# A change to a kernel

A Trainium2 kernel in raw Bass for eight cores. Each change is traced through the code before it is run; then its result is given, and at the end why.

## The reference

~~~python
import jax, jax.numpy as jnp
from jax import lax
import numpy as np
D_MODEL = 1024
BATCH = 8
SEQ = 2048
DEPTH = 1
DEC_BATCH = 128
DEC_SEQ = 1
PAST_LEN = 16384
PAGE_SIZE = 128
N_META = 16
POOL_WINDOWS = (2, 4, 8, 16)
N_POOL_GROUPS = len(POOL_WINDOWS)
POOL_WIDTH = D_MODEL // 2
POOL_GC = POOL_WIDTH // N_POOL_GROUPS
POOL_OUT_GC = D_MODEL // N_POOL_GROUPS
POOL_BUF = max(POOL_WINDOWS) - 1
CONV_WIDTH = D_MODEL // 2
CONV_W = 3
D_FF = 2816
EPS = 1e-6
IN_SIZES = (POOL_WIDTH, CONV_WIDTH, CONV_WIDTH, CONV_WIDTH, D_MODEL, D_MODEL)
IN_SPLITS = tuple(int(s) for s in np.cumsum(IN_SIZES)[:-1])
IN_TOTAL = int(sum(IN_SIZES))
kernel_name = "pool_shortconv_gated_hybrid_step"
def rmsnorm(x, g):
    xf = x.astype(jnp.float32)
    y = xf * lax.rsqrt(jnp.mean(xf * xf, axis=-1, keepdims=True) + EPS)
    return (y * g.astype(jnp.float32)).astype(x.dtype)
def causal_dwconv(x, buf, w):
    T = x.shape[1]
    xp = jnp.concatenate([buf.astype(x.dtype), x], axis=1)
    y = xp[:, 0:T] * w[0]
    for k in range(1, CONV_W):
        y = y + xp[:, k:k + T] * w[k]
    return y, xp[:, T:]
def multiscale_pool(u, buf, pos0, w_pool, scale):
    B, T, _ = u.shape
    up = jnp.concatenate([buf.astype(u.dtype), u], axis=1)
    cs = jnp.cumsum(up.astype(jnp.float32), axis=1)
    cs = jnp.pad(cs, ((0, 0), (1, 0), (0, 0)))
    hi = cs[:, POOL_BUF + 1:POOL_BUF + 1 + T]
    pos = (pos0 + jnp.arange(T)).astype(jnp.int32)
    uf = u.astype(jnp.float32)
    outs = []
    for g, w in enumerate(POOL_WINDOWS):
        sl = slice(g * POOL_GC, (g + 1) * POOL_GC)
        lo = cs[:, POOL_BUF + 1 - w:POOL_BUF + 1 - w + T, sl]
        cnt = jnp.minimum(w, pos + 1).astype(jnp.float32)[None, :, None]
        outs.append((hi[..., sl] - lo) / cnt - uf[..., sl])
    pooled = jnp.stack(outs, axis=2).astype(u.dtype)
    mixed = jnp.einsum('btgc,gco->btgo', pooled, w_pool).reshape(B, T, D_MODEL)
    return mixed * scale, up[:, T:]
def trunk_layer(x, pos0, buf_pool, buf_conv, buf_ffn, w_in, w_pool, pool_scale, w_conv,
                w_conv_out, w_o, w_up, w_ffn_conv, w_down, g_pre_mix, g_post_mix,
                g_pre_ffn, g_post_ffn):
    h = rmsnorm(x, g_pre_mix)
    z = h @ w_in
    u, v, bg, cg, ga, gb = jnp.split(z, IN_SPLITS, axis=-1)
    a, new_pool = multiscale_pool(u, buf_pool, pos0, w_pool, pool_scale)
    cv, new_conv = causal_dwconv(cg * v, buf_conv, w_conv)
    b = (bg * cv) @ w_conv_out
    merged = jax.nn.sigmoid(ga) * a + jax.nn.sigmoid(gb) * b
    x = x + rmsnorm(merged @ w_o, g_post_mix)
    h = rmsnorm(x, g_pre_ffn)
    upc, new_ffn = causal_dwconv(h @ w_up, buf_ffn, w_ffn_conv)
    gate, val = jnp.split(upc, 2, axis=-1)
    y = (jax.nn.silu(gate) * val) @ w_down
    x = x + rmsnorm(y, g_post_ffn)
    return x, new_pool, new_conv, new_ffn
def setup_inputs(seed: int = 0) -> dict:
    key = jax.random.key(seed)
    ks = jax.random.split(key, 20)
    f32 = jnp.float32
    nrm = lambda k, shape, s: jax.random.normal(k, shape, f32) * s
    return {
        "x_prompt": nrm(ks[0], (BATCH, SEQ, D_MODEL), 1.0),
        "x_sample": nrm(ks[1], (DEC_BATCH, DEC_SEQ, D_MODEL), 1.0),
        "state_pool": nrm(ks[2], (DEPTH, DEC_BATCH, POOL_BUF, POOL_WIDTH), 1.0),
        "state_conv": nrm(ks[3], (DEPTH, DEC_BATCH, CONV_W - 1, CONV_WIDTH), 1.0),
        "state_ffn": nrm(ks[4], (DEPTH, DEC_BATCH, CONV_W - 1, 2 * D_FF), 1.0),
        "meta_tokens": nrm(ks[5], (N_META, D_MODEL), 1.0),
        "w_in": nrm(ks[6], (DEPTH, D_MODEL, IN_TOTAL), D_MODEL ** -0.5),
        "w_pool": nrm(ks[7], (DEPTH, N_POOL_GROUPS, POOL_GC, POOL_OUT_GC), POOL_GC ** -0.5),
        "pool_scale": 1.0 + nrm(ks[8], (DEPTH, D_MODEL), 0.05),
        "w_conv": nrm(ks[9], (DEPTH, CONV_W, CONV_WIDTH), CONV_W ** -0.5),
        "w_conv_out": nrm(ks[10], (DEPTH, CONV_WIDTH, D_MODEL), CONV_WIDTH ** -0.5),
        "w_o": nrm(ks[11], (DEPTH, D_MODEL, D_MODEL), D_MODEL ** -0.5),
        "w_up": nrm(ks[12], (DEPTH, D_MODEL, 2 * D_FF), D_MODEL ** -0.5),
        "w_ffn_conv": nrm(ks[13], (DEPTH, CONV_W, 2 * D_FF), CONV_W ** -0.5),
        "w_down": nrm(ks[14], (DEPTH, D_FF, D_MODEL), D_FF ** -0.5),
        "g_pre_mix": 1.0 + nrm(ks[15], (DEPTH, D_MODEL), 0.05),
        "g_post_mix": 1.0 + nrm(ks[16], (DEPTH, D_MODEL), 0.05),
        "g_pre_ffn": 1.0 + nrm(ks[17], (DEPTH, D_MODEL), 0.05),
        "g_post_ffn": 1.0 + nrm(ks[18], (DEPTH, D_MODEL), 0.05),
    }
def reference(x_prompt, x_sample, state_pool, state_conv, state_ffn, meta_tokens, w_in, w_pool,
              pool_scale, w_conv, w_conv_out, w_o, w_up, w_ffn_conv, w_down, g_pre_mix,
              g_post_mix, g_pre_ffn, g_post_ffn):
    meta = jnp.broadcast_to(meta_tokens.astype(x_prompt.dtype)[None], (BATCH, N_META, D_MODEL))
    xp = jnp.concatenate([meta, x_prompt], axis=1)
    xs = x_sample
    zp_pool = jnp.zeros((BATCH, POOL_BUF, POOL_WIDTH), xp.dtype)
    zp_conv = jnp.zeros((BATCH, CONV_W - 1, CONV_WIDTH), xp.dtype)
    zp_ffn = jnp.zeros((BATCH, CONV_W - 1, 2 * D_FF), xp.dtype)
    pp, pc, pf, sp, sc, sf = [], [], [], [], [], []
    for l in range(DEPTH):
        params = (w_in[l], w_pool[l], pool_scale[l], w_conv[l], w_conv_out[l], w_o[l], w_up[l],
                  w_ffn_conv[l], w_down[l], g_pre_mix[l], g_post_mix[l], g_pre_ffn[l],
                  g_post_ffn[l])
        xp, np_, nc_, nf_ = trunk_layer(xp, 0, zp_pool, zp_conv, zp_ffn, *params)
        pp.append(np_); pc.append(nc_); pf.append(nf_)
        xs, ns_p, ns_c, ns_f = trunk_layer(xs, PAST_LEN, state_pool[l], state_conv[l],
                                           state_ffn[l], *params)
        sp.append(ns_p); sc.append(ns_c); sf.append(ns_f)
    y_prompt = xp[:, N_META:]
    y_sample = xs
    return (y_prompt, y_sample, jnp.stack(pp), jnp.stack(pc), jnp.stack(pf),
            jnp.stack(sp), jnp.stack(sc), jnp.stack(sf))
~~~

## The kernel

This version passes the check below. Parts that the changes do not touch are left out, as marked.

~~~python
import numpy as np
import concourse.bass as bass
import concourse.mybir as mybir
from concourse.bass_utils import run_bass_kernel_spmd
F32 = mybir.dt.float32
BF16 = mybir.dt.bfloat16
F32R = mybir.dt.float32r
AF = mybir.ActivationFunctionType
ALU = mybir.AluOpType
AX = mybir.AxisListType
NCORES = 8
NS = 16
D = 1024
KC = 8
# ... lines 15 to 19 left out
TA = (512, 392, 392, 392, 392)
OA = (0, 512, 904, 1296, 1688)
NTA = 5
NMX = 512
NA = 392
# ... lines 25 to 28 left out
NB = 464
FH = FC // 2
HW = FH * 128
JORD = [j for i in range(FH) for j in (i, FH + i)]
NBL = TB_N[-1]
T0B = 16
LO = T0B - 2
LOP = LO - 2
SBW = 52568
GR = 4
C_G1, C_G2, C_G3, C_G4, C_PS = 0, 8, 16, 24, 32
C_WC = 40
# ... lines 41 to 50 stand in the diff
SWITCH = 2600.0
DMAEARLY = 40000.0
class _Op:
    __slots__ = ("idx", "eng", "fn", "dma", "deps", "sig", "sem", "val", "dur", "byts", "pri",
                 "start", "end", "succ", "nd", "tab", "flt", "off")
class Sched:
    ENGS = ("pe", "act", "dve", "pool", "sp")
    def __init__(self):
        self.ops = []
        self.last_w = {}
        self.readers = {}
    def add(self, eng, fn, r=(), w=(), dma=False, dur=0.0, byts=0, pri=0, tab=None, after=(), flt=False):
        op = _Op()
        op.idx = len(self.ops)
        op.eng, op.fn, op.dma, op.dur, op.byts = eng, fn, dma, dur, byts
        op.pri, op.off = 0.0, pri
        op.sig, op.sem, op.val, op.tab, op.flt = False, None, 0, tab, flt
        raw, oth = set(), set()
        lw, rd = self.last_w, self.readers
        rt, wt = self._tok(r), self._tok(w)
        for t in rt:
            if t in lw:
                raw.add(lw[t])
            if isinstance(t, tuple) and t[0] == "ps":
                oth.update(x for x in rd.get(t, ()) if self.ops[x].eng != eng)
        for t in wt:
            if t in lw:
                oth.add(lw[t])
            oth.update(rd.get(t, ()))
        for t in rt:
            rd.setdefault(t, set()).add(op.idx)
        for t in wt:
            lw[t] = op.idx
            rd[t] = set()
        deps = set(raw)
        deps.update(x.idx for x in after if x is not None)
        for d in oth:
            dop = self.ops[d]
            if dop.eng == eng and eng == "pe":
                continue
            deps.add(d)
        deps.discard(op.idx)
        op.deps = deps
        self.ops.append(op)
        return op
    @staticmethod
    def _tok(xs):
        out = []
        for x in xs:
            if isinstance(x, tuple) and x and x[0] == "sb":
                out.extend(range(x[1] // GR, (x[1] + x[2] + GR - 1) // GR))
            else:
                out.append(x)
        return out
    def order(self):
# ... lines 106 to 109 left out
        for op in ops:
            for d in op.deps:
                ops[d].succ.append(op)
        at, t = {}, 0.0
        for op in ops:
            if op.eng == "pe" and not op.flt:
                at[op.idx] = t
                t += op.dur
        for op in reversed(ops):
            op.pri = at.get(op.idx, t + 1e5)
            for x in op.succ:
                op.pri = min(op.pri, x.pri - 100.0)
            if op.idx not in at:
                op.pri -= op.byts / 300.0 + 3000.0 if op.dma else 1.5 * op.dur
# ... lines 124 to 134 left out
        for op in ops:
            ready[op.idx] = 0.0
            if op.nd == 0:
                avail[op.eng].append(op)
        left = len(ops)
        while left:
            best = None
            for e in self.ENGS:
                a = avail[e]
                if e == "pe":
# ... lines 145 to 148 left out
                    if li < len(pe_flt) and not pe_flt[li].nd and (fi == len(pe_fix) or pe_flt[li].idx < pe_fix[fi].idx):
                        f = pe_flt[li]
                        sf = max(free[e], ready[f.idx])
                        if c is None or ready[f.idx] + max(1000.0, min(f.flt, f.pri - s - 4000.0)) <= s or sf <= s - 200.0:
# ... lines 153 to 155 left out
                else:
# ... lines 157 to 159 left out
                    c = min((x for x in a if ready[x.idx] <= s), key=lambda x: x.pri + x.off + (SWITCH if x.tab not in (None, tab) else 0.0) - (DMAEARLY if x.dma and e == "pool" else 0.0))
                    if c.tab not in (None, tab):
                        near = [x for x in a if x.tab == tab and ready[x.idx] <= s + 400.0]
                        if near:
                            c = min(near, key=lambda x: x.pri + x.off)
# ... lines 165 to 175 left out
            seqs[e].append(op)
            op.start = s
            if op.dma:
                s = max(s, ends[e].pop(0))
# ... lines 180 to 186 left out
                ends[e].append(op.end)
            elif e == "pe":
                if s - free[e] > 3400.0:
                    cold = s + 3500.0
                d = op.dur * (2.0 if s < cold else 1.0)
                free[e] = s + d
                op.end = free[e] + 165.0
            else:
# ... lines 195 to 197 left out
                op.end = s + op.dur
                free[e] = op.end + (30.0 if e == "pool" else -85.0)
            for x in op.succ:
# ... lines 201 to 208 left out
                if x.nd == 0:
                    avail[x.eng].append(x)
        self.seqs = seqs
        self.model_end = max(op.end for op in ops)
    def finalize(self, nc, stack, n_sp=14, n_pool=16):
# ... lines 214 to 218 left out
        for q in ("sp", "pool"):
            n, prev, uses = 0, {}, {}
            for op in self.seqs[q]:
# ... lines 222 to 225 left out
                uses[k] = uses.get(k, 0) + 1
# ... lines 227 to 240 left out
    def emit(self, eng, e):
        known = {}
        ops = self.ops
        for op in self.seqs[eng]:
# ... lines 245 to 250 left out
            for k, (s, v, _) in sorted(need.items(), key=lambda x: x[1][2]):
                if known.get(k, 0) >= v:
                    continue
                e.wait_ge(s, v)
                known[k] = v
            if op.fn is None:
                continue
            ins = op.fn(e)
            if op.sig:
                ins.then_inc(op.sem, 16 if op.dma else 1)
def build_nc():
    from contextlib import ExitStack
    nc = bass.Bass("TRN2", target_bir_lowering=False)
    def din(name, shape):
# ... lines 265 to 271 stand in the diff
    w_o = din("w_o", [8, 128, KC * 128])
    w_up = din("w_up", [44, 128, KC * 128])
    w_dn = din("w_dn", [8, 128, FC * 128])
    cst = din("cst", [128, 256])
    st_pool_d = din("st_pool", [128, 4, 15 * NS])
    st_conv_d = din("st_conv", [128, 4 * 2 * NS])
    st_ffn_d = din("st_ffn", [128, 44 * 2 * NS])
    g4_d = din("g4", [128, D])
    yT = dout("yT", [128, KC, NTOK - NBL])
    y_last = dout("y_last", [NBL, D])
    o_small = dout("o_small", [128, 196])
    o_ffn_tail = dout("o_ffn_tail", [128, 44 * 18])
    o_pool_sa = dout("o_pool_sa", [128, 4, 14 * NS])
# ... lines 285 to 288 left out
    xtok = nc.dram_tensor("xtok", [NBL, D], F32).ap()
# ... lines 290 to 292 left out
    big = stack.enter_context(nc.sbuf_tensor("big", [128, SBW], F32))
    f32r = stack.enter_context(nc.sbuf_tensor("f32r", [128, 128 + NMX], F32R))
    ps = stack.enter_context(nc.psum_tensor("ps", [128, 4096], F32))
    class Buf:
        def __init__(self, off, n, width, bf16=False):
# ... lines 298 to 303 left out
            flat = big[:, off:off + self.words]
            if bf16:
                flat = flat.bitcast(BF16)
            self.flat = flat
            self.ap = flat.rearrange("p (c n) -> p c n", c=n)
        def t(self, c0=0, n=None):
            n = self.n - c0 if n is None else n
            return ("sb", self.off + c0 * self.cw, n * self.cw)
# ... lines 312 to 321 left out
    ONESB = com(1, 128, True)
    ONES = ONESB.ap[:, 0, :]
# ... lines 324 to 328 left out
    W_IN = wa(32, KC * 128, True)
    W_POOL = wa(8, 128, True)
    W_CO = wa(8, 4 * 128, True)
    W_O = wa(8, KC * 128, True)
    A0 = wa.o
    def per_tile(n, bf16, offs):
        return [Buf(o, n, TA[t], bf16) for t, o in enumerate(offs)]
# ... lines 336 to 343 left out
    UW, PW = NMX + 16, NMX + 8
    U = al(4, UW)
# ... lines 346 to 357 left out
    X = per_tile(KC, False, [o_x, W_O.off] + [o_cv + 5 * NA + 32] * 3)
    R = per_tile(KC, False, [o_r] + [X[2].end] * 4)
    XSQ2 = per_tile(KC, True, [o_sq2] + [R[1].end] * 4)
    H2S = [XSQ2[0]] + per_tile(KC, True, [o_h2s] * NTA)[1:4] + [XSQ2[4]]
    MERGED = per_tile(KC, True, [o_merged] * NTA)
    RAW = [MERGED[0], Buf(o_gt, KC, NA, True)]
    PS = [(1, 0), (1, 2)] + [(0, None)] * 3
    H = per_tile(KC, True, [o_h1 if t % 2 else o_h0 for t in range(NTA)])
    GT = per_tile(4, False, [o_gt] * NTA)
    POOLED = per_tile(4, True, [POOLB.off, o_h2s] + [POOLB.off] * 3)
    BGCV = per_tile(4, True, [BGCVB.off, POOLED[1].end] + [BGCVB.off] * 3)
    CV = [Buf(o_cv, 2, NMX), Buf(o_r, 3, NA)] + [Buf(o_cv, 3, NA)] * 3
    PT = [Buf(o_pt, 2, UW), Buf(CV[1].end, 2, NA + 16)] + [Buf(CV[2].end, 2, NA + 16)] * 3
    assert PT[2].end <= X[2].off and BGCV[1].end <= U.off and PT[1].end <= R[0].end
# ... lines 372 to 377 left out
        def t(self, i):
            return self.b[i].t()
# ... lines 380 to 382 left out
    W_UP = Blocks([W0 + BW * i for i in range(16)] + [U.off + BW * i for i in range(NMID)] +
                  [W0 + BW * (16 + i) for i in range(16)])
    assert U.off + BW * NMID <= F_END
    DW = FC * 64
    ring = Alloc(W_POOL.off)
    W_DN = [ring(1, FC * 128, True) for _ in range(4)]
# ... lines 389 to 398 left out
    TB.append(bl(2, NB))
    g0 = bl(FC, TB_N[0], True)
    assert h2a.off >= GT[4].end and g0.end <= U.off, (h2a.off, g0.end)
    bl = Alloc(U.off + BW * NMID)
# ... lines 403 to 450 left out
    RING = [(t, p, md) for t in range(1, NTB - 1) for p, md in STEPS if t < NTB - 2 or p in WSRC]
# ... lines 452 to 460 left out
    def sw_load(s):
        if s >= len(RING):
            return
        _, p, md = RING[s]
# ... lines 465 to 473 left out
    def bank(b, n, lo=0):
        return ps[:, b * 512 + lo:b * 512 + n]
    S = Sched()
    bank_rr = [0]
    SB = 7
    def next_bank():
        b = bank_rr[0]
        bank_rr[0] = (b + 1) % 7
        return b
# ... lines 483 to 499 left out
    def sp_dma(out, in_, r, w, byts, pri=0, after=()):
        return S.add("sp", lambda e: e.dma_start(out=out, in_=in_), r, w, dma=True, byts=byts, pri=pri, after=after)
# ... lines 502 to 508 left out
    def wload(buf, src, m, after=()):
        rows, per = buf.n // src.shape[0], src.shape[2]
        return pool_dma(buf.flat[:, m * per:(m + 1) * per], src[m], [], [buf.t(m * rows, rows)], 128 * per * 4, mx=2048,
                        after=after)
# ... lines 513 to 518 left out
    def load_x(t, parts, after=()):
        st, N = 4 // parts, TA[t]
        return [sp_dma(X[t].flat[:, q * st * 2 * N:(q + 1) * st * 2 * N].rearrange("p (c n) -> p c n", c=st),
                       xT[t][q * st:(q + 1) * st].rearrange("c p n -> p c n"),
                       [], [X[t].t(2 * q * st, 2 * st)], 128 * 2 * st * N * 4, after=after) for q in range(parts)]
# ... lines 524 to 528 left out
    def tree(sq, n, w=4):
        while w > 1:
# ... lines 531 to 535 left out
    def sums(sq, n, lo=0, flt=2500.0):
# ... lines 537 to 548 left out
    def rstd(sq, i, sq2, n, lo=0, flt=2500.0):
        tree(sq, n)
        sums(sq, n, lo, flt=flt)
        ln_exp(i, n, lo=lo, sq=sq2)
    def prenorm_sq(t, q):
        sq = H[t]
        N = TA[t]
        act(lambda e: e.activation(out=sq.ap[:, 2 * q:2 * q + 2, 0:N], in_=X[t].ap[:, 2 * q:2 * q + 2, :], func=AF.Square),
            [X[t].t(2 * q, 2)], [sq.t(2 * q, 2)], 2 * N)
    def prenorm(t):
        for q in range(4):
            prenorm_sq(t, q)
        rstd(H[t], *(PS[t] if t > 1 else PS[t][::-1]), TA[t])
        for k in range(KC):
            prenorm_h(t, k)
    def prenorm_h(t, k):
        hb = H[t]
        dve(lambda e: e.scalar_tensor_tensor(out=hb.ap[:, k, :], in0=X[t].ap[:, k, :], scalar=cc(C_G1 + k),
                                             in1=SD.ap[:, PS[t][0], 0:TA[t]], op0=ALU.mult, op1=ALU.mult),
            [X[t].t(k, 1), SD.t(PS[t][0], 1), KCST], [hb.t(k, 1)], TA[t], stt=True)
    def lo_of(t, lo):
        return lo if t == 0 else 0
    def win_group(t, jj, b, lo, hb, k0=0, k1=KC):
        N = TA[t]
        wb = W_IN.ap[:, jj, :].rearrange("p (k c) -> p k c", k=KC)
        pe([(bank(b, N, lo), wb[:, k, :], hb.ap[:, k, lo:N]) for k in range(k0, k1)], [W_IN.t(jj, 1), hb.t(k0, k1 - k0)],
           [("ps", b)], N - lo, start=k0 == 0, stop=k1 == KC)
    cv_rr = [0] * NTA
    cv_of = {}
    def conv_c(t, c):
        last = t == NTA - 1
        N, lo = TA[t], lo_of(t, LO)
        cb = CV[t]
        s = cv_rr[t] % cb.n
        cv_rr[t] += 1
        cv_of[(t, c)] = s
        cv = cb.ap[:, s, lo:N]
        p = P.ap[:, c, :]
        T = cb.t(s, 1)
        act(lambda e: e.activation(out=cv, in_=p[:, 2 + lo:2 + N], func=AF.Copy, scale=cc(C_WC + c)),
            [P.t(c, 1), KCST], [T], N, ap=1)
        for k in (1, 2):
            dve(lambda e, k=k: e.scalar_tensor_tensor(out=cv, in0=p[:, 2 + k + lo:2 + k + N], scalar=cc(C_WC + 4 * k + c),
                                                      in1=cv, op0=ALU.mult, op1=ALU.add),
                [P.t(c, 1), T, KCST], [T], N, stt=True)
        if last:
            cs = cb.ap[:, s, SCA:NA]
            sc = ST_CONV.ap[:, c, :].rearrange("p (r s) -> p r s", r=2)
            dve(lambda e: e.tensor_scalar(out=cs, in0=sc[:, 0, :], scalar1=cc(C_WC + c), scalar2=None, op0=ALU.mult),
                [ST_CONV.t(), KCST, T], [T], NS)
            dve(lambda e: e.scalar_tensor_tensor(out=cs, in0=sc[:, 1, :], scalar=cc(C_WC + 4 + c), in1=cs,
                                                 op0=ALU.mult, op1=ALU.add), [ST_CONV.t(), KCST, T], [T], NS)
            dve(lambda e: e.scalar_tensor_tensor(out=cs, in0=p[:, 4 + SCA:4 + NA], scalar=cc(C_WC + 8 + c), in1=cs,
                                                 op0=ALU.mult, op1=ALU.add), [P.t(c, 1), KCST, T], [T], NS)
        else:
            act(lambda e: e.activation(out=p[:, 2:4], in_=p[:, N + 2:N + 4], func=AF.Copy), [P.t(c, 1)], [P.t(c, 1)], 2)
    def pool_c(t, c):
        last = t == NTA - 1
        N, lo = TA[t], lo_of(t, LO)
        w = WINS[c]
        W = N + 16
        u = U.ap[:, c, :]
        pt = PT[t]
        cur, ct = u, U.t(c, 1)
        s, at = 1, 1
        i = 0
        while s < w:
# ... lines 616 to 623 left out
        dve(lambda e: e.scalar_tensor_tensor(out=po[:, lo:N], in0=cur[:, 16 + lo:W], scalar=1.0 / w, in1=u[:, 16 + lo:W],
                                             op0=ALU.mult, op1=ALU.subtract), [ct, U.t(c, 1)], [pd.t(c, 1)], N, stt=True)
        tm = RED.ap[:, c, :]
        if t == 0 and w > LO:
# ... lines 628 to 630 left out
            dve(lambda e: e.tensor_tensor(out=po[:, lo:16], in0=tm[:, lo:16], in1=u[:, 16 + lo:32], op=ALU.subtract),
                [RED.t(c, 1), U.t(c, 1), pd.t(c, 1)], [pd.t(c, 1)], NS)
        if last:
            dve(lambda e: e.tensor_tensor(out=tm, in0=tm, in1=u[:, 16 + SCA:W], op=ALU.add),
                [RED.t(c, 1), U.t(c, 1)], [RED.t(c, 1)], NS)
            dve(lambda e: e.scalar_tensor_tensor(out=po[:, SCA:NA], in0=tm, scalar=1.0 / w, in1=u[:, 16 + SCA:W],
                                                 op0=ALU.mult, op1=ALU.subtract),
                [RED.t(c, 1), U.t(c, 1), pd.t(c, 1)], [pd.t(c, 1)], NS)
        else:
            act(lambda e: e.activation(out=u[:, 1:16], in_=u[:, N + 1:W], func=AF.Copy), [U.t(c, 1)], [U.t(c, 1)], 15)
    def load_states():
        sp_dma(ST_POOL.flat.rearrange("p (c n) -> p c n", c=4), st_pool_d, [], [ST_POOL.t()], 128 * 960 * 4,
               after=[wo[7]])
        sp_dma(ST_CONV.flat, st_conv_d, [], [ST_CONV.t()], 128 * 128 * 4, after=[wo[7]])
        for c, w in enumerate(WINS):
            sp_c = ST_POOL.ap[:, c, :].rearrange("p (r s) -> p r s", r=15)
            if w == 2:
                dve(lambda e, c=c, sp_c=sp_c: e.tensor_copy(out=RED.ap[:, c, :], in_=sp_c[:, 14, :]),
                    [ST_POOL.t(c, 1)], [RED.t(c, 1)], NS)
            else:
                dve(lambda e, c=c, w=w, sp_c=sp_c: e.tensor_reduce(
                    out=RED.ap[:, c, :], in_=sp_c[:, 16 - w:15, :].rearrange("p r s -> p s r"), axis=AX.X, op=ALU.add),
                    [ST_POOL.t(c, 1)], [RED.t(c, 1)], NS * w)
    def F_lo(t, i):
        return lo_of(t, {"u": 0, "b": LO}.get(FSEQ[i][0], LOP))
    def F_block(t, i, b=None):
        kind, c = FSEQ[i]
        N, lo = TA[t], F_lo(t, i)
        raw = t < 2 and i < NRAW
        if b is None:
            b = next_bank()
            win_group(t, i, b, lo, RAW[t] if raw else H[t])
        src = bank(b, N, lo)
        if kind == "v":
            pv = P.ap[:, c, 4 + lo:4 + N]
            if raw:
                dve(lambda e: e.tensor_tensor(out=pv, in0=src, in1=SD.ap[:, PS[t][1], lo:N], op=ALU.mult),
                    [("ps", b), SD.t(PS[t][1], 1)], [P.t(c, 1)], N)
            else:
                act(lambda e: e.activation(out=pv, in_=src, func=AF.Copy), [("ps", b)], [P.t(c, 1)], N, psum=True)
        elif kind == "c":
            pv = P.ap[:, c, 4 + lo:4 + N]
            dve(lambda e: e.tensor_tensor(out=pv, in0=src, in1=pv, op=ALU.mult), [("ps", b), P.t(c, 1)], [P.t(c, 1)], N)
            conv_c(t, c)
        elif kind == "u":
            u = U.ap[:, c, 16:16 + N]
            if raw:
                dve(lambda e: e.tensor_tensor(out=u, in0=src, in1=SD.ap[:, PS[t][0], 0:N], op=ALU.mult),
                    [("ps", b), SD.t(PS[t][0], 1)], [U.t(c, 1)], N)
            else:
                act(lambda e: e.activation(out=u, in_=src, func=AF.Copy), [("ps", b)], [U.t(c, 1)], N, psum=True)
            pool_c(t, c)
        else:
            bg, cb, s = BGCV[t], CV[t], cv_of[(t, c)]
            dve(lambda e: e.tensor_tensor(out=bg.ap[:, c, lo:N], in0=src, in1=cb.ap[:, s, lo:N], op=ALU.mult),
                [("ps", b), cb.t(s, 1)], [bg.t(c, 1)], N)
    def small_states():
        sg = STG.ap[:, 0, :]
        for lo, n, src, buf in ((0, 15, U.ap[:, :, 16 + SCA - 15:16 + SCA], U), (60, 2, P.ap[:, :, 4 + SCA - 2:4 + SCA], P),
                                (68, NS, U.ap[:, :, 16 + SCA:16 + NA], U), (132, NS, P.ap[:, :, 4 + SCA:4 + NA], P)):
            S.add("pool", lambda e, lo=lo, n=n, src=src: e.tensor_copy(
                out=sg[:, lo:lo + 4 * n].rearrange("p (c n) -> p c n", c=4), in_=src), [buf.t()], [STG.t()], dur=250)
        sp_dma(o_small, sg[:, 0:196], [STG.t()], ["o1"], 128 * 196 * 4)
    gt_rr = [0]
    def gt():
        i = gt_rr[0]
        gt_rr[0] = (i + 1) % 4
        return i
    def gates(t, m):
        N, lo = TA[t], lo_of(t, LO)
        out = []
        for i in range(2):
            b, g = next_bank(), gt()
            win_group(t, 16 + 2 * m + i, b, lo, H[t])
            act(lambda e, b=b, g=g: e.activation(out=GT[t].ap[:, g, lo:N], in_=bank(b, N, lo), func=AF.Sigmoid),
                [("ps", b)], [GT[t].t(g, 1)], N, psum=True, tab="sig")
            out.append(g)
        return out
    def merge(t, m, ga, gb):
        N, lo = TA[t], lo_of(t, LO)
        bp, bo = next_bank(), next_bank()
# ... lines 712 to 724 left out
    def wo_mm(t, b, m, k0, k1):
        N, lo = TA[t], lo_of(t, LO)
# ... lines 727 to 729 left out
    def wo_evac(t, b, m):
        N, lo = TA[t], lo_of(t, LO)
# ... lines 732 to 735 left out
    def WO(t, split=False, hook=None):
        bs = [next_bank() for _ in range(3)] if split else []
        for k0, k1 in ((0, 6), (6, 7), (7, 8)):
            for m, b in enumerate(bs):
                wo_mm(t, b, m, k0, k1)
        for m in range(8):
            if m < len(bs):
                b = bs[m]
            else:
                b = next_bank()
# ... lines 746 to 749 left out
    def epi_n1(t):
        rstd(XSQ2[t], 0 if t == NTA - 1 else 1, None, TA[t], lo_of(t, LO), flt=5000.0 if t == NTA - 1 else 2500.0)
    def epi_r(t, q):
        N, lo = TA[t], lo_of(t, LO)
        last = t == NTA - 1
        tt = pool_tt if last else dve
        rs = 0 if last else 1
        k = 2 * q
        r = R[t].ap[:, k:k + 2, lo:N]
        tt(lambda e: e.tensor_tensor(out=r, in0=r, in1=SD.ap[:, rs, lo:N].unsqueeze(1).to_broadcast([128, 2, N - lo]),
                                     op=ALU.mult), [R[t].t(k, 2), SD.t(rs, 1)], [R[t].t(k, 2)], 2 * N)
        if last:
# ... lines 762 to 768 stand in the diff
        if q % 2:
            h = q // 2
            M = min(N, NTOK - NBL - OA[t])
            sp_dma(yT[:, 4 * h:4 * h + 4, OA[t] + lo:OA[t] + M], R[t].ap[:, 4 * h:4 * h + 4, lo:M],
                   [R[t].t(4 * h, 4)], [("y", t, h)], 128 * 4 * M * 4)
    def epi_n2(t):
        rstd(XSQ2[t], 0 if t == NTA - 1 else 2, None, TA[t], lo_of(t, LO), flt=5500.0 if t == NTA - 1 else 4000.0)
    def epi_x(t, k):
        N, lo = TA[t], lo_of(t, LO)
        last = t == NTA - 1
        rs = 0 if last else 2
        r, h = R[t].ap[:, k, lo:N], H2S[t].ap[:, k, lo:N]
        dve(lambda e: e.scalar_tensor_tensor(out=h, in0=r, scalar=cc(C_G3 + k), in1=SD.ap[:, rs, lo:N],
                                             op0=ALU.mult, op1=ALU.mult),
            [R[t].t(k, 1), SD.t(rs, 1), KCST], [H2S[t].t(k, 1)], N, stt=True, pri=-30000 if last else 0, after=[last_pe[0]] if last else ())
        if k % 4 == 3:
            q = k // 4
            sp_dma(h2T[:, 4 * q:4 * q + 4, OA[t] + lo:OA[t] + N], H2S[t].ap[:, 4 * q:4 * q + 4, lo:N], [H2S[t].t(4 * q, 4)],
                   [("h2", t, q)], 128 * 4 * N * 2)
    def tiles_a(lo, hi):
        return [t for t in range(NTA) if OA[t] < hi and lo < OA[t] + TA[t]]
    def load_h2(t):
        lo, n = T0B + OB[t] - 2, TB_N[t] + 2
        hb = H2[t % 2]
        sp_dma(hb.ap[:, :, 0:n], h2T[:, :, lo:lo + n],
               [("h2", a, q) for a in tiles_a(lo, lo + n) for q in range(2)], [hb.t()], 128 * KC * n * 2, pri=-80000.0 if t < 2 else -15000.0)
    set_rr = [0]
    prod = [None]
    def pair(t, q):
# ... lines 798 to 802 left out
        N = TB_N[t]
        n = N - NS if last else N
        hv = []
        for half in range(2):
            b = next_bank()
# ... lines 808 to 812 left out
            hv.append((b, half * FC + j, T.ap[:, half, :], T.t(half, 1)))
        b0, b1 = hv[0][0], hv[1][0]
        both = ps[:, b0 * 512:b0 * 512 + 1024].rearrange("p (h c) -> p h c", h=2) if b1 == b0 + 1 else None
        pieces = [(both, HS[:, j, :, :], [("ps", b0), ("ps", b1)])] if both is not None else [
            (ps[:, b * 512:b * 512 + 512].unsqueeze(1), HS[:, j, h:h + 1, :], [("ps", b)]) for h, b in enumerate((b0, b1))]
# ... lines 818 to 839 left out
        prod[0] = S.add("pool", lambda e: e.tensor_tensor(out=gb.ap[:, q, 0:n], in0=g, in1=v, op=ALU.mult),
              [T.t()], [("sb", gb.off + q * gb.cw, n // 2)], dur=n * 2.17 + 100)
    def sample_cols():
        t = NTB - 1
        gb, N = G[t % 2], TB_N[t]
# ... lines 845 to 862 left out
    def sumb(t, which):
        h = TB_N[t] // 2
        (p0, h0), (p1, h1), op, o = {
            "A": ((0, 0), (1, 1), ALU.add, SA), "B": ((1, 0), (1, 1), ALU.add, SB5),
            "C": ((1, 0), (0, 0), ALU.subtract, (1, 0)), "D": ((1, 1), (0, 1), ALU.subtract, SA),
# ... lines 868 to 874 left out
    RHS = {"A": SA, "B": SB5, "C": (1, 0), "D": SA, "E": (0, 1), "F": (0, 0), "G": (1, 1)}
    def wdown0(s):
        t, m = 0, ROWS[s]
        gb, N = G[t], TB_N[t]
        b = next_bank()
        wt = W_DN[s % NW]
        wb = wt.flat.rearrange("p (k c) -> p k c", k=FC)
# ... lines 882 to 891 left out
    def wdown(t, i):
        p, md = STEPS[i]
        N = TB_N[t]
        h = N // 2
        if (t, p, md) in RING:
            s = RING.index((t, p, md))
            wt = W_DN[s % NR]
            wb, wk = wt.flat.rearrange("p (m k c) -> p m k c", m=2, k=FH), wt.t()
# ... lines 900 to 934 left out
        elif p == "D":
# ... lines 936 to 939 left out
        if p in "DE":
            first = p == "D" and md == 0
# ... lines 942 to 947 left out
    def epi_y(t):
        N = TB_N[t]
        tree(YSQ, N, 1)
        sums(YSQ, N)
        ln_exp(0, N, ps_out=True)
        lo = T0B + OB[t]
        for q in (0, 2, 1, 3):
            for m in (2 * q, 2 * q + 1):
                dve(lambda e, m=m: e.scalar_tensor_tensor(out=Y.ap[:, m, 0:N], in0=Y.ap[:, m, 0:N], scalar=cc(C_G4 + m),
                                                          in1=bank(SB, N), op0=ALU.mult, op1=ALU.mult),
                    [Y.t(m, 1), ("ps", SB), KCST], [Y.t(m, 1)], N, stt=True, pri=-4000.0)
            if t == NTB - 2:
                y2, x2 = Y.ap[:, 2 * q:2 * q + 2, 0:N], X3[q // 2].ap[:, 2 * (q % 2):2 * (q % 2) + 2, 0:N]
                pool_tt(lambda e, y2=y2, x2=x2: e.tensor_tensor(out=y2, in0=y2, in1=x2, op=ALU.add),
                        [Y.t(2 * q, 2), X3[q // 2].t(2 * (q % 2), 2)], [Y.t(2 * q, 2)], 2 * N, after=[prod[0]])
                sp_dma(yT[:, 2 * q:2 * q + 2, lo:lo + N], y2, [Y.t(2 * q, 2)], [("yo", t, q)], 128 * 2 * N * 4)
# ... lines 964 to 967 left out
    def x_tok(i, k):
        sl = XTR[i % len(XTR)]
        c0 = T0B + OB[NTB - 1] - OA[NTA - 1]
        dve(lambda e: e.transpose(out=sl.ap[:, 0, :], in_=R[NTA - 1].ap[:, k, c0:c0 + NBL]), [R[NTA - 1].t(k, 1)], [sl.t()],
            NBL, after=[last_pe[0]])
        for b in range(4):
            sp_dma(xtok[:, k * 128 + 32 * b:k * 128 + 32 * b + 32].rearrange("(c j) i -> j c i", j=32),
                   sl.ap[32 * b:32 * b + 32, 0, :].rearrange("j (c i) -> j c i", i=32), [sl.t()], [("xt", k, b)],
                   250e3)
    def down_last():
# ... lines 978 to 986 left out
        for u, groups in enumerate((((1, 0, 4), (0, 0, 4)), ((1, 0, 4), (0, 0, 2), (0, 2, 4)))):
            bias = None
            for gi, (h, m0, m1) in enumerate(groups):
                n = 128 * (m1 - m0)
                c0 = 512 * h + 128 * m0
                b = next_bank()
# ... lines 993 to 1013 left out
                if not lastg:
                    o = new()
                    if bias is None:
                        dve(lambda e, o=o, sc=sc: e.tensor_scalar(out=col(o), in0=col(sc), scalar1=1.0 / D, scalar2=EPS,
                                                                  op0=ALU.mult, op1=ALU.add), [ctk(sc)], [ctk(o)], 1)
                    else:
                        dve(lambda e, o=o, sc=sc, p=bias: e.scalar_tensor_tensor(out=col(o), in0=col(sc), scalar=1.0 / D, in1=col(p),
# ... lines 1021 to 1024 left out
            act(lambda e, l=l, sc=sc, p=bias: e.activation(out=col(l), in_=col(sc), func=AF.Ln, scale=1.0 / D, bias=col(p)),
                [ctk(sc), ctk(bias)], [ctk(l)], 1, ap=1, tab="ln")
            act(lambda e, l=l, r=r: e.activation(out=col(r), in_=col(l), func=AF.Exp, scale=-0.5), [ctk(l)], [ctk(r)], 1, tab="ln")
            for c0, n in ((512, 512), (0, 512)):
# ... lines 1029 to 1033 left out
                sp_dma(y_last[128 * u:128 * u + 128, c0:c0 + n], yk, [tk], [("yl", u, c0)], 128 * n * 4)
    def pre_ffn_load():
        sp_dma(ST_FFN.flat, st_ffn_d, [], [ST_FFN.t()], 128 * 1408 * 4, after=[last_pe[0]])
    def pre_ffn():
        st = ST_FFN.flat.rearrange("p (c r s) -> p c r s", c=44, r=2)
        w0b = cc(C_WF, 44).unsqueeze(2).to_broadcast([128, 44, NS])
        w1b = cc(C_WF + 44, 44).unsqueeze(2).to_broadcast([128, 44, NS])
        du = 704 * 2.2 + 100
        S.add("pool", lambda e: e.tensor_tensor(out=st[:, :, 0, :], in0=st[:, :, 0, :], in1=w0b, op=ALU.mult),
              [ST_FFN.t(), KCST], [ST_FFN.t()], dur=du, after=[last_pe[0]])
        S.add("pool", lambda e: e.tensor_tensor(out=st[:, :, 1, :], in0=st[:, :, 1, :], in1=w1b, op=ALU.mult),
              [ST_FFN.t(), KCST], [ST_FFN.t()], dur=du, after=[last_pe[0]])
        S.add("pool", lambda e: e.tensor_tensor(out=PREW.ap, in0=st[:, :, 0, :], in1=st[:, :, 1, :], op=ALU.add),
              [ST_FFN.t()], [PREW.t()], dur=du)
        sp_dma(pre_d, PREW.flat, [PREW.t()], ["pre"], 128 * 44 * NS * 4)
    def warm(n):
        pe([(bank(6, 128), ONES, ONES)] * n, [ONESB.t()], [("ps", 6)], 128)
    N0 = TA[0]
# ... lines 1052 to 1068 stand in the diff
            wload(W_IN, w_in, 16 + 2 * m + i, after=[xs0[1]])
        wload(W_CO, w_co, m, after=[xs0[1]])
# ... lines 1071 to 1094 stand in the diff
    for k in range(KC):
        if k % 2:
            act(lambda e, k=k: e.activation(out=RAW[1].ap[:, k, :], in_=X[1].ap[:, k, :], func=AF.Copy, scale=cc(C_G1 + k)),
                [X[1].t(k, 1), KCST], [RAW[1].t(k, 1)], NA, ap=1)
        else:
            dve(lambda e, k=k: e.tensor_scalar(out=RAW[1].ap[:, k, :], in0=X[1].ap[:, k, :], scalar1=cc(C_G1 + k),
                                               scalar2=None, op0=ALU.mult), [X[1].t(k, 1), KCST], [RAW[1].t(k, 1)], NA,
                rate=2.0)
    prenorm(1)
    wo = [wload(W_O, w_o, m, after=[xs0[1]]) for m in range(8)]
    seq = [(0, i) for i in range(NRAW, M0)] + [(1, i) for i in range(NRAW)] + [(0, i) for i in range(M0, M1)]
    for i in range(NRAW, 16):
        seq += [(1, i)] + ([(0, M1 + i - NRAW)] if M1 + i - NRAW < 16 else [])
    bs = {}
    for t, i in seq:
        if (t, i) == (1, 0):
            bs = {(1, c): next_bank() for c in range(4)}
            for k0, k1 in ((0, 4), (4, 6), (6, 8)):
                for (_, c), b in bs.items():
                    win_group(1, c, b, F_lo(1, c), RAW[1], k0, k1)
        F_block(t, i, bs.get((t, i)))
    L = NTA - 1
    def B(t):
        g = {0: gates(t, 0)}
        for m in range(8):
            if m < 7:
                g[m + 1] = gates(t, m + 1)
            merge(t, m, *g[m])
# ... lines 1123 to 1132 left out
    load_x(2, 2, after=[wo[7]])
# ... lines 1134 to 1139 left out
    for t in range(2, L):
        for i in range(16):
            F_block(t, i)
# ... lines 1143 to 1149 left out
    for i in range(16):
        F_block(L, i)
# ... lines 1152 to 1167 left out
    last_loads += [lambda q=q: sp_dma(X3[q].ap, yT[:, 4 * q:4 * q + 4, lo3:lo3 + TB_N[3]],
                                      [("y", a, q) for a in tiles_a(lo3, lo3 + TB_N[3])], [X3[q].t()], 128 * 4 * TB_N[3] * 4,
                                      after=[last_pe[0]]) for q in range(2)]
    last_loads += [lambda: sp_dma(G4B.ap[:, 0, :], g4_d, [], [G4B.t()], 128 * D * 4, after=[last_pe[0]])]
    last_loads += [lambda u=u: sp_dma(XTOK[u].ap[:, 0, :], xtok[128 * u:128 * u + 128, :],
                                      [("xt", k, b) for k in range(8) for b in range(4)], [XTOK[u].t()], 128 * D * 4,
                                      after=[last_pe[0]]) for u in range(2)]
    LAST = (6, 7, 9, 11, 12, 13, 17, 18, 14, 15, 16, 19, 20)
    for t in range(NTB):
# ... lines 1177 to 1181 left out
        if t == NTB - 1:
            sp_dma(PRE.flat, pre_d, ["pre"], [PRE.t()], 128 * 44 * NS * 4, pri=-15000.0)
        for j in range(FC):
# ... lines 1185 to 1195 left out
            for i in [i for i, x in enumerate(WD[t - 1]) if t > 0 and x == j]:
# ... lines 1197 to 1202 left out
                else:
                    wdown(t - 1, i)
                    if i in (2, 3, 4, 5, 6):
                        sumb(t - 1, {2: "A", 3: "B", 4: "C", 5: "D", 6: "E"}[i])
            if 0 < t < NTB - 1 and j == EPY[t - 1]:
                epi_y(t - 1)
            if t == 2 and j == 10:
                sp_dma(o_pool_sa, st_pool_d[:, :, NS:15 * NS], [], ["o3"], 128 * 896 * 4, after=[last_pe[0]])
                sp_dma(o_conv_st, st_conv_d, [], ["o5"], 128 * 128 * 4, after=[last_pe[0]])
            if t == 3 and j == 10:
                sp_dma(o_ffn_st, st_ffn_d, [], ["o7"], 128 * 1408 * 4, after=[last_pe[0]])
            if t == NTB - 1:
                for x in [x for x, at in enumerate(LAST) if at == j]:
# ... lines 1216 to 1219 left out
    sp_dma(o_ffn_tail, TAIL.ap[:, 0, :], [("tail", j) for j in range(44)] + [TAIL.t()], ["o8"], 128 * 792 * 4)
    down_last()
    op = S.add("sp", None)
    op.deps |= {o.idx for o in S.ops if o.dma}
    S.finalize(nc, stack)
    build_nc.sched = S
    with nc.Block() as block:
        @block.tensor
        def _(e):
            S.emit("pe", e)
        @block.scalar
        def _(e):
            S.emit("act", e)
        @block.vector
        def _(e):
            S.emit("dve", e)
        @block.gpsimd
        def _(e):
            S.emit("pool", e)
        @block.sync
        def _(e):
            S.emit("sp", e)
    stack.close()
    return nc
def _blk(w, nk):
    K, C = w.shape
    return np.ascontiguousarray(w.reshape(nk, 128, C // 128, 128).transpose(1, 2, 0, 3))
def _vec(v):
    return v.reshape(-1, 128).T
_NC_CACHE = {}
def kernel(x_prompt, x_sample, state_pool, state_conv, state_ffn, meta_tokens, w_in, w_pool,
# ... lines 1251 to 1257 left out
    win = np.asarray(w_in, f)[0]
    win_b = _blk(win, KC)[:, WIN_ORDER]
    wpool = np.asarray(w_pool, f)[0]
    wpool_b = wpool.transpose(1, 0, 2).reshape(128, 4, 2, 128)
# ... lines 1262 to 1276 left out
    cst[:, C_WC:C_WC + 12] = wc.reshape(3, 4, 128).transpose(2, 0, 1).reshape(128, 12)
    wf = np.asarray(w_ffn_conv, f)[0]
    cst[:, C_WF:C_WF + 132] = wf.reshape(3, 44, 128).transpose(2, 0, 1).reshape(128, 132)
    for c, w in enumerate(WINS):
        for t in range(16):
            cst[:, C_IC + 16 * c + t] = 1.0 / min(w, t + 1)
    shared = {
        "w_in": np.ascontiguousarray(win_b.reshape(128, 32, -1).transpose(1, 0, 2)),
        "w_pool": np.ascontiguousarray(wpool_b.reshape(128, 1, -1).transpose(1, 0, 2)),
        "w_co": np.ascontiguousarray(wco_b.reshape(128, 8, -1).transpose(1, 0, 2)),
        "w_o": np.ascontiguousarray(wo_b.reshape(128, 8, -1).transpose(1, 0, 2)),
        "w_up": np.ascontiguousarray(wup_b.reshape(128, 44, -1).transpose(1, 0, 2)),
        "w_dn": np.ascontiguousarray(wdn_b.reshape(128, 8, -1).transpose(1, 0, 2)),
        "cst": cst,
        "g4": np.ascontiguousarray(np.broadcast_to(np.asarray(g_post_ffn, f)[0], (128, D))),
    }
    in_maps = []
    for b in range(NCORES):
        sl = slice(NS * b, NS * b + NS)
        X = np.concatenate([meta_tokens, x_prompt[b], x_sample[sl, 0]], axis=0)
# ... lines 1297 to 1303 stand in the diff
            state_conv[0, sl].reshape(NS, 2, 4, 128).transpose(3, 2, 1, 0).reshape(128, -1))
        m["st_ffn"] = np.ascontiguousarray(
            state_ffn[0, sl].reshape(NS, 2, 44, 128).transpose(3, 2, 1, 0).reshape(128, -1))
        in_maps.append(m)
    if "nc" not in _NC_CACHE:
        _NC_CACHE["nc"] = build_nc()
    nc = _NC_CACHE["nc"]
    res = run_bass_kernel_spmd(nc, in_maps, core_ids=list(range(NCORES)))
    outs = res.results
    NSAMP = NS * NCORES
    y_prompt = np.zeros((B, 2048, D), f)
    y_sample = np.zeros((NSAMP, 1, D), f)
# ... lines 1316 to 1321 left out
    for b in range(NCORES):
        r = outs[b]
        sl = slice(NS * b, NS * b + NS)
        Y = np.concatenate([r["yT"].reshape(128, KC, NTOK - NBL).transpose(2, 1, 0).reshape(NTOK - NBL, D),
                            r["y_last"].reshape(NBL, D)], axis=0)
# ... lines 1327 to 1329 left out
        nsp_p[0, b] = sm[:, 0:60].reshape(128, 4, 15).transpose(2, 1, 0).reshape(15, 512)
        nsc_p[0, b] = sm[:, 60:68].reshape(128, 4, 2).transpose(2, 1, 0).reshape(2, 512)
        tail = r["o_ffn_tail"].reshape(128, 44, 18)
        nsf_p[0, b] = tail[:, :, 0:2].transpose(2, 1, 0).reshape(2, 2 * DFF)
        nsf_s[0, sl, 1] = tail[:, :, 2:18].transpose(2, 1, 0).reshape(NS, 2 * DFF)
        nsf_s[0, sl, 0] = r["o_ffn_st"].reshape(128, 44, 2, NS)[:, :, 1, :].transpose(2, 1, 0).reshape(NS, 2 * DFF)
        nsp_s[0, sl, 0:14] = r["o_pool_sa"].reshape(128, 4, 14, NS).transpose(3, 2, 1, 0).reshape(NS, 14, 512)
        nsp_s[0, sl, 14] = sm[:, 68:132].reshape(128, 4, NS).transpose(2, 1, 0).reshape(NS, 512)
        nsc_s[0, sl, 0] = r["o_conv_st"].reshape(128, 4, 2, NS)[:, :, 1, :].transpose(2, 1, 0).reshape(NS, 512)
        nsc_s[0, sl, 1] = sm[:, 132:196].reshape(128, 4, NS).transpose(2, 1, 0).reshape(NS, 512)
    return (y_prompt, y_sample, nsp_p, nsc_p, nsf_p, nsp_s, nsc_s, nsf_s)
~~~

## The check

Each version is built for the chip and then run in the instruction-level simulator with its race detector on. The run must end, and the outputs must be finite and agree with the reference within bounds. A version can fail by a data race, a semaphore race, a deadlock, NaN or inf, wrong values, a read of memory that it has not written, or a refusal by the build. The simulator fills memory that was never written with NaN and refuses most reads of bytes that still belong to an earlier tile. The race detector takes semaphore waits and drains, with what follows from them, as order. Queue order serves between TensorE's matmuls and transposes, except in the row-tile case below; on another engine it does not order a compute instruction's write after an earlier compute instruction's read, whatever the distance. It also counts as data races, when nothing orders them, two engines on one PSUM bank and 32-partition quadrant, reads included; two matmuls from different row tiles of one tiling mode into one bank and quadrant; and two Pool instructions in which different Q7 cores both read or both write the same 16 partitions, the cores being counted from each operand's start partition. A wait on an engine's compute instruction covers its earlier compute instructions. Most reads of SBUF or PSUM bytes last written under another tensor's name are refused, padding included.

## Change 1, to the kernel above

~~~diff
--- before.py
+++ after.py
@@ -41,10 +41,9 @@
 C_WF = 52
 C_IC = 184
 C_EPS = 248
-FSEQ = (("v", 0), ("c", 0), ("v", 1), ("c", 1), ("u", 0), ("b", 0), ("v", 2), ("c", 2),
-        ("b", 1), ("v", 3), ("c", 3), ("b", 2), ("u", 1), ("b", 3), ("u", 2), ("u", 3))
-NRAW = 5
-M0, M1 = 8, 12
+FSEQ = (("v", 0), ("c", 0), ("v", 1), ("c", 1), ("u", 0), ("v", 2), ("c", 2), ("v", 3), ("c", 3), ("b", 0), ("b", 1), ("b", 2), ("u", 1), ("b", 3), ("u", 2), ("u", 3))
+NRAW = 9
+M0, M1 = 11, 13
 WIN_ORDER = [{"u": 0, "v": 4, "b": 8, "c": 12}[_k] + _c for _k, _c in FSEQ]
 for _c in range(8):
     WIN_ORDER += [16 + _c, 24 + _c]
@@ -265,7 +264,7 @@
         return nc.dram_tensor(name, list(shape), F32, kind="ExternalInput").ap()
     def dout(name, shape):
         return nc.dram_tensor(name, list(shape), F32, kind="ExternalOutput").ap()
-    xT = [din("xT%d" % t, [4, 128, 2 * TA[t]]) for t in range(NTA)]
+    xT = [din("xT%d" % t, [4, 128, 2 * TA[t]] if t else [8, 128, TA[t]]) for t in range(NTA)]
     w_in = din("w_in", [32, 128, KC * 128])
     w_pool = din("w_pool", [1, 128, 8 * 128])
     w_co = din("w_co", [8, 128, 4 * 128])
@@ -762,7 +761,7 @@
             tt(lambda e: e.tensor_tensor(out=r, in0=r, in1=X[t].ap[:, k:k + 2, lo:N], op=ALU.add),
                [R[t].t(k, 2), X[t].t(k, 2)], [R[t].t(k, 2)], 2 * N)
         else:
-            xs = xT[t][q].rearrange("p (c n) -> p c n", c=2)[:, :, lo:N]
+            xs = (xT[t][q].rearrange("p (c n) -> p c n", c=2) if t else xT[t][k:k + 2].rearrange("c p n -> p c n"))[:, :, lo:N]
             pool_dma(r, xs, [R[t].t(k, 2)], [R[t].t(k, 2)], 2 * 128 * 2 * N * 4, acc=True)
         act(lambda e: e.activation(out=XSQ2[t].ap[:, k:k + 2, lo:N], in_=r, func=AF.Square),
             [R[t].t(k, 2)], [XSQ2[t].t(k, 2)], 2 * N)
@@ -1052,17 +1051,17 @@
     PARTS0 = ((0, 2), (2, 2), (4, 2), (6, 1), (7, 1))
     xs0 = []
     for q, (k, m) in enumerate(PARTS0):
-        xs0.append(sp_dma(X[0].flat[:, k * N0:(k + m) * N0], xT[0][k // 2][:, k % 2 * N0:(k % 2 + m) * N0], [], [X[0].t(k, m)],
+        xs0.append(sp_dma(X[0].ap[:, k:k + m, :], xT[0][k:k + m].rearrange("c p n -> p c n"), [], [X[0].t(k, m)],
                           128 * m * N0 * 4, pri=-2e6 + 4e4 * q))
         if q == 0:
             sp_dma(CST, cst, [], [KCST], 128 * 256 * 4, pri=-2e6 + 2e4)
-    S.add("pool", lambda e: e.memset(ONES, 1.0 / D), [], [ONESB.t()], dur=200)
-    S.add("pool", lambda e: e.memset(U.ap[:, :, 0:16], 0.0), [], [U.t()], dur=150)
+    S.add("pool", lambda e: e.memset(ONES, 1.0 / D), [], [ONESB.t()], dur=200, pri=-1e6)
+    S.add("pool", lambda e: e.memset(U.ap[:, :, 0:16], 0.0), [], [U.t()], dur=150, pri=-1e6)
     S.add("dve", lambda e: e.memset(cc(C_EPS), EPS), [KCST], ["eps"], dur=100)
     S.add("dve", lambda e: e.tensor_copy(out=ONESR, in_=ONES), [ONESB.t()], ["onesr"], dur=250)
     warm(60)
     for i in range(16):
-        wload(W_IN, w_in, i, after=[xs0[1 if i else 0]])
+        wload(W_IN, w_in, i, after=[xs0[0 if i < 6 else 1]] if i > 3 else [])
     wload(W_POOL, w_pool, 0, after=[xs0[1]])
     for m in range(8):
         for i in range(2):
@@ -1071,24 +1070,24 @@
     for q in range(4):
         pool_dma(X[1].flat[:, 2 * q * NA:2 * (q + 1) * NA], xT[1][q], [], [X[1].t(2 * q, 2)],
                  128 * 2 * NA * 4, after=[xs0[1]])
-    b0 = next_bank()
+    b0 = [next_bank() for _ in range(4)]
     for k, m in PARTS0:
         act(lambda e, k=k, m=m: e.activation(out=XSQ2[0].ap[:, k:k + m, :], in_=X[0].ap[:, k:k + m, :], func=AF.Square),
             [X[0].t(k, m)], [XSQ2[0].t(k, m)], m * N0)
         for r in range(k, k + m):
             dve(lambda e, k=r: e.tensor_scalar(out=RAW[0].ap[:, k, :], in0=X[0].ap[:, k, :], scalar1=cc(C_G1 + k), scalar2=None,
                                                op0=ALU.mult), [X[0].t(r, 1), KCST], [RAW[0].t(r, 1)], N0, rate=2.0)
-    for k, m in PARTS0:
-        if k == 6:
-            win_group(0, 0, b0, F_lo(0, 0), RAW[0], 0, 6)
+    for i, (k, m) in enumerate(PARTS0):
         pe([(bank(SB, N0), ONES, XSQ2[0].ap[:, r, :]) for r in range(k, k + m)], [ONESB.t(), XSQ2[0].t(k, m)],
            [("ps", SB)], N0, start=k == 0, stop=k == 7)
-        if k < 4:
-            warm(20)
+        if i < 2:
+            warm(16)
+        for g, (a, z) in {1: [(0, (0, 4))], 2: [(0, (4, 6)), (1, (0, 6))], 3: [(0, (6, 7)), (1, (6, 7)), (2, (0, 7))],
+                          4: [(g, (7, 8)) for g in range(3)] + [(3, (0, 8))]}.get(i, []):
+            win_group(0, g, b0[g], F_lo(0, g), RAW[0], a, z)
     ln_exp(0, N0, sq=1)
-    win_group(0, 0, b0, F_lo(0, 0), RAW[0], 6, 8)
     for i in range(NRAW):
-        F_block(0, i, b0 if i == 0 else None)
+        F_block(0, i, b0[i] if i < 4 else None)
         if i == 1:
             for k in range(KC):
                 prenorm_h(0, k)
@@ -1297,7 +1296,8 @@
         xt = X.reshape(NTOK, KC, 128).transpose(2, 1, 0)
         m = dict(shared)
         for t in range(NTA):
-            m["xT%d" % t] = np.ascontiguousarray(xt[:, :, OA[t]:OA[t] + TA[t]].reshape(128, 4, -1).transpose(1, 0, 2))
+            m["xT%d" % t] = np.ascontiguousarray(
+                xt[:, :, OA[t]:OA[t] + TA[t]].reshape(128, 4 if t else 8, -1).transpose(1, 0, 2))
         m["st_pool"] = np.ascontiguousarray(
             state_pool[0, sl].reshape(NS, 15, 4, 128).transpose(3, 2, 1, 0).reshape(128, 4, 15 * NS))
         m["st_conv"] = np.ascontiguousarray(
~~~

### Trace

1. Hunks in order.
   - `FSEQ` is reordered, `NRAW` goes from 5 to 9, and `M0, M1` from 8, 12 to 11, 13. This touches `WIN_ORDER`, `F_block`, `seq`, the P, U, CV and BGCV buffers and the SD rows.
   - `xT0` becomes `[8, 128, 512]`; other tiles keep `[4, 128, 2*TA[t]]`.
   - `epi_r` reads `xT[0][k:k+2]` for t = 0.
   - The first loads use `X[0].ap[:, k:k + m, :]`. Two Pool memsets get `pri=-1e6`. `W_IN` blocks 0 to 3 lose their `after`.
   - `b0` becomes four banks, and the matmuls of groups 0 to 3 are interleaved with the sums in bank 7.
   - The host packing of `xT0` follows the new shape.

2. `FSEQ` positions are now 0 v0, 1 c0, 2 v1, 3 c1, 4 u0, 5 v2, 6 c2, 7 v3, 8 c3, 9 b0, 10 b1, 11 b2, 12 u1, 13 b3, 14 u2, 15 u3. Every kind and channel appears once, sixteen in all. `WIN_ORDER` is computed from `FSEQ`, and the host selects columns by `_blk(win, KC)[:, WIN_ORDER]`, so block i of `w_in` still holds the weights that `FSEQ[i]` names.

3. Does `NRAW = 9` put a block on the raw path that does not scale? Raw means `t < 2 and i < NRAW`, positions 0 to 8. These are v, c and u only. The v branch multiplies by `SD.ap[:, PS[t][1], lo:N]` and the u branch by `SD.ap[:, PS[t][0], 0:N]`. The c branch multiplies the raw product by the scaled v. The b branch has no scale, but its first position is 9, which takes `H[t]`. No block is unscaled.

4. Does `seq` cover all blocks? It emits (0,9), (0,10), then (1,0) to (1,8), then (0,11), (0,12), then (1,9), (0,13), (1,10), (0,14), (1,11), (0,15), (1,12) to (1,15). Tile 0 already did 0 to 8. Each pair occurs once. For U, u1 of tile 0 at (0,12) precedes (1,12), u2 at (0,14) precedes (1,14), and u3 at (0,15) precedes (1,15). For P, all v and c of tile 0 precede (1,0). The carried columns in U and P are therefore produced before tile 1 consumes them.

5. The convolution result lives in the rotating buffer `CV[t]`. Is a slot still held by the right channel when its b block reads it? The lines are `s = cv_rr[t] % cb.n`, `cv_rr[t] += 1`, `cv_of[(t, c)] = s`, and the reader `bg, cb, s = BGCV[t], CV[t], cv_of[(t, c)]`. The sizes are printed and unchanged: `CV = [Buf(o_cv, 2, NMX), Buf(o_r, 3, NA)] + [Buf(o_cv, 3, NA)] * 3`.
   - Old order, tile 0, two slots: c0 to slot 0, c1 to slot 1, b0 reads 0, c2 to slot 0, b1 reads 1, c3 to slot 1, b2 reads 0, b3 reads 1. Each read came before reuse.
   - New order, tile 0: c0 at position 1 writes slot 0, c1 at position 3 writes slot 1, c2 at position 6 writes slot 0 again, c3 at position 8 writes slot 1 again. Then b0 at position 9 looks up `cv_of[(0, 0)]` = 0 and reads the convolution of channel block 2. b1 reads slot 1, which holds channel block 3. b2 and b3 read the right ones.
   - New order, tiles 1 to 4, three slots: c0, c1, c2 take 0, 1, 2, and c3 takes 0. b0 reads slot 0, which holds channel block 3.
   
   In every tile, `bg.ap[:, 0, lo:N]` becomes bg of block 0 times the convolution of the wrong block; in tile 0 block 1 is wrong too.

6. Does the scheduler keep c2's write behind b0's read? `add` builds dependencies in the order of the calls. When c2 is added, the readers and writers of slot 0 so far are c0's own instructions; b0's read has not been added. When b0 is added, its read of `cb.t(s, 1)` finds `last_w` set by c2 (c3 for later tiles). So b0 waits for the overwriting value. That order is enforced, and c2's first write waits for c0's last instruction. The clobber is fully ordered, hence not a race, and it is independent of the chosen schedule. No cycle comes of it, because every edge that `add` builds goes from an earlier call to a later one.

7. The overwritten values are finite. Tile 0's slot 0 columns `lo:N` with `LO` = 14 are written by c2 over the same range as c0, so b0 reads no unwritten column. In the last tile the sample columns from `SCA` are likewise rewritten by `cs`. The wrong `bgcv` goes through `W_CO` and adds to `merged`, so `yT`, `y_last` and the FFN tail are altered in about a quarter of the convolution width (half in tile 0's columns). RMS normalisation afterwards does not cancel a change of direction.

8. New `xT0` accesses. The host gives `reshape(128, 8, -1).transpose(1, 0, 2)`, that is [8, 128, 512]. The load takes `xT[0][k:k + m]` as "p c n" into `X[0].ap[:, k:k + m, :]`: for (0, 2) chunks 0 and 1, for (4, 2) chunks 4 and 5, for (7, 1) chunk 7. Destination partitions stay in dim 0. In `epi_r`, k = 2q gives chunks 0-1 up to 6-7, cut to `lo:N`, the shape of `r`. These agree.

9. Interleaved groups. `b0` takes banks 0 to 3; sums use bank 7 and `warm` uses bank 6. Group 0 runs k 0-4, 4-6, 6-7, 7-8; group 1 runs 0-6, 6-7, 7-8; group 2 runs 0-7, 7-8; group 3 runs 0-8. Each starts once at `k0 == 0` and ends at 8. The Trainium skill says a `first_mm` clears bits over its whole bank on the quadrants it writes; the open groups sit in separate banks, so none clears another's. After i = 1, RAW chunks 0 to 3 exist; after i = 2, 0 to 5; after i = 3, 0 to 6. Each matmul carries the RAW tokens as reads, so the data is waited for. `F_block(0, i, b0[i])` for i < 4 evacuates these banks; block 4 takes bank 4.

10. Pool changes. The loads of `W_IN` 0 to 3 carry no `after`, but their write tokens remain, and `win_group` reads `W_IN.t(jj, 1)`, so they are waited for. The memset priorities alter order only; `ONESB.t()` and `U.t()` are still the written tokens. Lines 214 to 240, which allocate semaphores, are left out and not judged.

11. Weighing. The printed lines show no new race, cycle or illegal operand. The slot reuse of step 5 is certain in every tile and on every schedule: b0 multiplies by another channel block's convolution. The forecast is a run that ends with finite outputs that disagree with the reference.

Verdict before the run: it gives wrong values (chance of passing: 3 in 100).

### Result

The version gave wrong values.

~~~text
output 0 (8, 2048, 1024): relative error 4.823e-01 (under 2e-2 is asked for); farthest at (3, 452, 130): -2.1669750213623047 for 5.006617069244385
output 1 (128, 1, 1024): relative error 3.634e-01 (under 2e-2 is asked for); farthest at (102, 0, 622): 3.7816321849823 for 0.5675780773162842
output 2 (1, 8, 15, 512): relative error 2.342e-03 (under 2e-2 is asked for); farthest at (0, 3, 14, 188): 1.3795783519744873 for 1.3895771503448486
output 3 (1, 8, 2, 512): relative error 3.238e-03 (under 2e-2 is asked for); farthest at (0, 2, 0, 248): -2.7400705814361572 for -2.761927366256714
output 4 (1, 8, 2, 5632): relative error 3.969e-01 (under 2e-2 is asked for); farthest at (0, 1, 1, 5533): -0.13894543051719666 for -2.18829607963562
output 5 (1, 128, 15, 512): relative error 6.095e-04 (under 2e-2 is asked for); farthest at (0, 23, 14, 65): 0.06096756458282471 for 0.07193845510482788
output 6 (1, 128, 2, 512): relative error 2.349e-03 (under 2e-2 is asked for); farthest at (0, 72, 1, 131): -7.769609451293945 for -7.74513053894043
output 7 (1, 128, 2, 5632): relative error 2.700e-01 (under 2e-2 is asked for); farthest at (0, 39, 1, 2720): -1.2297152280807495 for 0.9334030747413635
~~~

## Trying a fix

Step 5 of the trace found this fault. Outputs 0, 1, 4 and 7 (relative errors 4.823e-01, 3.634e-01, 3.969e-01, 2.700e-01) lie downstream of `bgcv`; outputs 2, 3, 5 and 6, taken from `U` and `P`, stay under 2e-2. The reordered `FSEQ` needs each convolution held back until its `CV` slot is read.

~~~diff
--- before.py
+++ after.py
@@ -671,5 +671,6 @@
             pv = P.ap[:, c, 4 + lo:4 + N]
             dve(lambda e: e.tensor_tensor(out=pv, in0=src, in1=pv, op=ALU.mult), [("ps", b), P.t(c, 1)], [P.t(c, 1)], N)
-            conv_c(t, c)
+            if c < CV[t].n:
+                conv_c(t, c)
         elif kind == "u":
             u = U.ap[:, c, 16:16 + N]
@@ -684,4 +685,6 @@
             dve(lambda e: e.tensor_tensor(out=bg.ap[:, c, lo:N], in0=src, in1=cb.ap[:, s, lo:N], op=ALU.mult),
                 [("ps", b), cb.t(s, 1)], [bg.t(c, 1)], N)
+            if c + cb.n < 4:
+                conv_c(t, c + cb.n)
     def small_states():
         sg = STG.ap[:, 0, :]
~~~

Block b0 now reads slot 0 before the next convolution is added, and in tile 0 b1 likewise frees slot 1 for c3. Convolutions still run in order 0 to 3, so `cv_rr` gives matching slots. The risk is `P` being rewritten first, but tile 0's delayed ones finish at positions 9 and 10, before (1, 0). No space is added. Left-out aliases and the semaphore allocation remain a small risk; a pass is expected. Chance of passing: 90 in 100.

The patched version passed the check.

The run confirms the cause and the patch cures the fault; no chip ran it. All of change 1 stays, but the convolutions of c2 and c3 in tile 0, and of c3 elsewhere, are now added only after the b block that reads their slot: b0, and b1 for c3 of tile 0. Two wordings need correcting. "each convolution held back" is too wide: only those with `c >= CV[t].n` are. "taken from `U` and `P`" is partly false: outputs 5 and 6 also copy rows of `st_pool_d` and `st_conv_d`.

## Why change 1 failed

`conv_c` picks a slot by `s = cv_rr[t] % cb.n` and never checks that the slot's last reader has been added. The rule that decides the case is that a rotating slot may be refilled only after its reader has been added; it comes from the code's own rotation. Before the change `FSEQ` alone protected these lines: c2 came after b0, c3 after b1. A chip would compute the same wrong values, since the overwrite is fixed in program dependencies.

The trace in hindsight. The forecast was right and for the real cause. Step 5 decided it by running the slot rotation against the order of `FSEQ`; step 6 ruled out a race. Recounted, the positions in step 2, the sequence in step 4, the slots in step 5 and the matmul ranges in step 9 hold. Step 10 counts all of lines 214 to 240 as left out, though lines 219 to 221 and 226 are printed. Step 1 omits that `W_IN` blocks 4 and 5 move from `xs0[1]` to `xs0[0]`. The patched version keeps the new `xT0` packing, the four interleaved groups and the Pool priorities, so its pass bears out steps 8 to 10 for this check and settles what step 10 left open, the semaphore allocation.

To carry over. When a change reorders producers and consumers that share slots taken by a plain round-robin counter, replay the slot numbers against each consumer for the smallest ring, since a dependency tracker orders the overwrite without objecting.
